# A change to a kernel

A Trainium2 kernel in Tile. Each change is traced through the code before it is run; then its result is given, and at the end why.

## The inputs

From the reference program:

~~~python
D_MODEL = 1024
BATCH = 1
SEQ = 512
DEPTH = 1
CTX_LEN = 256
GRID_W = 64
N_MOD = 6
EPS = 1e-6
LRU_WIDTH = 1024
LRU_BLOCKS = 8
LRU_BLOCK = LRU_WIDTH // LRU_BLOCKS
CONV_WIDTH = 4
CONV_LEFT = 2
LRU_C = 8.0
HG_HEADS = 8
HG_DK = 128
HG_DV = 128
HG_QK_WIDTH = HG_HEADS * HG_DK
HG_V_WIDTH = HG_HEADS * HG_DV
HG_CHUNK = 64
N_EXPERTS = 32
TOP_K = 4
D_FF = 1024
SWIGLU_LIMIT = 7.0
SWIGLU_ALPHA = 1.702
MOE_BLOCK = 128
IN_SIZES = (LRU_WIDTH, LRU_WIDTH, HG_QK_WIDTH, HG_QK_WIDTH, HG_QK_WIDTH, HG_V_WIDTH, HG_V_WIDTH, D_MODEL, D_MODEL)
IN_COLS = sum(IN_SIZES)
kernel_name = "hybrid_rglru_hgrn2_moe_dit_block"
_first_inputs = setup_inputs
_narrow_inputs = setup_inputs
~~~

The reference program's inputs, by name, type and shape:

~~~text
x: float32 [1, 512, 1024]
c: float32 [1, 1024]
ctx: float32 [1, 256, 1024]
c_ctx: float32 [1024]
ada_w: float32 [1, 1024, 6144]
ada_b: float32 [1, 6144]
norm1_g: float32 [1, 1024]
norm2_g: float32 [1, 1024]
w_in: float32 [1, 1024, 9216]
lru_conv_w: float32 [1, 4, 1024]
lru_conv_b: float32 [1, 1024]
lru_wa: float32 [1, 2, 8, 128, 128]
lru_ba: float32 [1, 2, 8, 128]
lru_wx: float32 [1, 2, 8, 128, 128]
lru_bx: float32 [1, 2, 8, 128]
lru_lam: float32 [1, 2, 1024]
hg_lb_logits: float32 [2, 1024]
hg_norm_g: float32 [1, 128]
w_branch_a: float32 [1, 1024, 1024]
w_branch_b: float32 [1, 1024, 1024]
w_out: float32 [1, 1024, 1024]
router_w: float32 [1, 1024, 32]
router_b: float32 [1, 32]
moe_w1: float32 [1, 32, 1024, 2048]
moe_b1: float32 [1, 32, 2048]
moe_w2: float32 [1, 32, 1024, 1024]
moe_b2: float32 [1, 32, 1024]
final_g: float32 [1024]
~~~

## The kernel

This version passes the check below. Parts that the changes do not touch are left out, as marked.

~~~python
from contextlib import ExitStack
import concourse.bass as bass
import concourse.tile as tile
from concourse import mybir
from concourse.masks import make_identity
F32 = mybir.dt.float32
F32R = mybir.dt.float32r
BF16 = mybir.dt.bfloat16
F16 = mybir.dt.float16
I32 = mybir.dt.int32
U8 = mybir.dt.uint8
AF = mybir.ActivationFunctionType
OP = mybir.AluOpType
AX = mybir.AxisListType
PSUM = bass.MemoryType.PSUM
P = 128
D = 1024
KT = D // P
T = 512
TT = T // P
C = 256
CT = C // P
H = 8
E = 32
EPS = 1e-6
GELU_C = 0.7978845608028654
TRASH = 4 * T
XS = 1024.0
GS = 16384.0
WA = 7
WL = 9
UG = 4
ET = mybir.EngineType
MAN = {ET.PE, ET.DVE, ET.Activation, ET.SP}
KS = 6
NG = 2
LU = 1
UI = 2
LD = 2
def body(ctx, tc, a, out, dbg):
    nc = tc.nc
    V, S, G, PE = nc.vector, nc.scalar, nc.gpsimd, nc.tensor
    def pool(stack, name, bufs=1, **kw):
        return stack.enter_context(tc.tile_pool(name=name, bufs=bufs, reuse_waits="tile", **kw))
    cst = pool(ctx, "cst")
    ident = cst.tile([P, P], F32, name="ident")
    make_identity(nc, ident)
    ones = cst.tile([P, P], F32, name="ones")
    V.memset(ones, 1.0)
    epsc = cst.tile([P, 1], F32, name="epsc")
    V.memset(epsc, EPS)
    vecT = cst.tile([P, P], F32, name="vecT")
    sT = cst.tile([P, KT, 2], F32, name="sT")
    mod01 = cst.tile([P, 2, KT, 2], F32, name="mod01")
    scA = cst.tile([P, KT, 2], F32, name="scA")
    ngh = cst.tile([P, 1], F32, name="ngh")
    lbT = cst.tile([P, H], F32, name="lbT")
    omT = cst.tile([P, H], F32, name="omT")
    c2T = cst.tile([P, H], F32, name="c2T")
    lp = cst.tile([P, 16], F32, name="lp")
    ln = cst.tile([P, 16], F32, name="ln")
    bah = cst.tile([P, 32], F32, name="bah")
    m3T = cst.tile([P, KT], F32, name="m3T")
    m4T = cst.tile([P, KT], F32, name="m4T")
    n2T = cst.tile([P, KT], F32, name="n2T")
    mrow = [cst.tile([P, 512], F32, name=f"mrow{i}") for i in range(2)]
    lbd = tc.dram_tile([2, D], F32, name="lbd")
    bd = tc.dram_tile([96, 3 * D], BF16, name="bd")
    def rstd(r, q, v):
        S.activation(q, v, AF.Sqrt, scale=1.0 / D, bias=epsc)
        V.tensor_scalar(v, v, 1.0 / D, EPS, op0=OP.mult, op1=OP.add)
        V.reciprocal(r, q)
        V.scalar_tensor_tensor(q, r, r, v, op0=OP.mult, op1=OP.mult)
        V.tensor_scalar(q, q, -0.5, 1.5, op0=OP.mult, op1=OP.add)
        V.tensor_mul(r, r, q)
    def split(dst, src, tmp):
        for i in range(len(dst)):
            S.copy(dst[i], src)
            if i < len(dst) - 1:
                V.tensor_sub(tmp, src, dst[i])
                src = tmp
    pre = ExitStack()
    yst = ExitStack()
    wp = pool(pre, "wp", side="right")
    psA = pool(pre, "psA", 4, space=PSUM)
    psB = pool(pre, "psB", 4, space=PSUM)
    def bank(p=None, name="aux"):
        return (p or psB).tile([P, 512], F32, name=name)
    ybp = pool(yst, "ybp")
    yb = [ybp.tile([P, T], F32, name="yb", bufs=KT) for _ in range(KT)]
    hst = ExitStack()
    hp = pool(hst, "hp", side="right")
    hT = [hp.tile([P, KT, T], F32R, name=f"hT{i}") for i in range(2)]
    hcst = ExitStack()
    hcp = pool(hcst, "hcp", side="right")
    hcT = [hcp.tile([P, KT, C], F32R, name=f"hcT{i}") for i in range(2)]
    def wpiece(src, shape=None, scale=None):
        raw = wp.tile([P, 512], F32, name="w_raw", bufs=4)
        nc.sync.dma_start(raw if shape is None else raw.rearrange("p (s c) -> p s c", s=shape), src)
        if scale is not None:
            G.tensor_mul(raw, raw, scale)
        hi = wp.tile([P, 512], F32R, name="w_hi", bufs=4)
        lo = wp.tile([P, 512], F32R, name="w_lo", bufs=4)
        S.copy(hi, raw)
        V.tensor_sub(lo, raw, hi.bitcast(F32))
        return hi, lo
    def mm3(acc, l, r, first, last):
        for i, (x, y) in enumerate(((l[0], r[0]), (l[0], r[1]), (l[1], r[0]))):
            PE.matmul(acc, x, y, start=first and i == 0, stop=last and i == 2)
    w_in = a["w_in"][0].rearrange("r (s c) -> r s c", c=D)
    def projection(cols, act, n=4, ctx_cols=0, tform=False, shape=None, ps=psA):
        accs = [bank(ps, "acc" if ps is psA else "aux") for _ in range(n)]
        caccs = [bank() for _ in range(CT)] if ctx_cols else []
        def step(k, w=None, between={}):
            w = w or wpiece(cols(k), shape)
            f, l = k == 0, k == KT - 1
            for c in range(n):
                cs = slice(c * P, (c + 1) * P)
                if tform:
                    mm3(accs[c], [h[:, k, cs] for h in act], w, f, l)
                else:
                    mm3(accs[c], [x[:, cs] for x in w], [h[k] if type(h) is list else h[:, k, :] for h in act], f, l)
                for g in between.get(c, ()):
                    g()
            for c in range(len(caccs)):
                mm3(caccs[c], [h[:, k, c * P:(c + 1) * P] for h in hcT], w, f, l)
        return accs, caccs, step
    def project(*args, **kw):
        accs, caccs, step = projection(*args, **kw)
        for k in range(KT):
            step(k)
        return accs, caccs
    def win(s, c0):
        return lambda k: w_in[k * P:(k + 1) * P, s, c0:c0 + 512]
    with ExitStack() as st:
        s1 = pool(st, "s1")
        vec0 = s1.tile([16, P], F32, name="vec0")
        vec1 = s1.tile([24, P], F32, name="vec1")
        vec = s1.tile([P, P], F32, name="vec")
        V.memset(vec[0:32, :], 0.0)
        r8 = lambda ap: ap.rearrange("(k p) -> k p", p=P)
        xt = [s1.tile([P, D], F32, name=f"xt{t}") for t in range(TT + CT)]
        nc.sync.dma_start(vec0[0:8, :], r8(a["c"][0]))
        S.dma_start(vec0[8:16, :], r8(a["c_ctx"]))
        nc.sync.dma_start(xt[0], a["x"][0, 0:P, :])
        G.dma_start(vec1[0:8, :], r8(a["norm1_g"][0]))
        G.dma_start(vec1[8:24, :], r8(a["ada_b"][0, 0:2 * D]))
# ... lines 148 to 157 left out
        for t in range(1, TT):
            nc.sync.dma_start(xt[t], a["x"][0, t * P:(t + 1) * P, :])
        adv = a["ada_w"][0].rearrange("r (m q c) -> r m q c", m=6, q=4)
        aw = {}
        def ada(q):
            for k in range(KT):
                aw[q, k] = s1.tile([P, 2, 256], F32, name="aw", bufs=16)
                nc.sync.dma_start(aw[q, k], adv[k * P:(k + 1) * P, 0:2, q])
        ada(0)
        man = ExitStack()
        man.enter_context(tc.manual_schedule(engines=MAN))
        S.activation(lp[:, 0:1], epsc, AF.Tanh)
        pv = bank()
        PE.transpose(pv[:, :16], vec0, ident[:16, :16])
        V.tensor_copy(vecT[:, :16], pv[:, :16])
        th = s1.tile([P, 16], F32, name="th16")
        S.activation(th, vecT[:, 0:16], AF.Tanh, scale=0.5)
        S.activation(lp[:, 0:1], epsc, AF.Sqrt)
        V.scalar_tensor_tensor(th, th, 1.0, vecT[:, 0:16], op0=OP.add, op1=OP.mult)
        V.tensor_scalar_mul(sT.rearrange("p k s -> p s k"), th.rearrange("p (s k) -> p s k", s=2), 0.5)
        sz = s1.tile([P, KT, 32], F32, name="sz")
        V.memset(sz, 0.0)
        V.tensor_copy(sz[:, :, 0:2], sT)
        abT = s1.tile([P, 2, KT], F32, name="abT")
        ssq = s1.tile([P, TT + CT], F32, name="ssq")
        rst = s1.tile([P, TT + CT], F32, name="rst")
        nrq = s1.tile([P, TT + CT], F32, name="nrq")
        junk = s1.tile([P, D], F32, name="junk")
        xT = s1.tile([P, KT, T], F32, name="xT")
        cT = s1.tile([P, KT, C], F32, name="cT")
        mrs = [s1.tile([P, P], F32, name=f"mr{i}") for i in range(2)]
        def squares(t):
            S.activation(junk, xt[t], AF.Square, accum_out=ssq[:, t:t + 1])
        def rows(t):
            v, q, r = ssq[:, t:t + 1], nrq[:, t:t + 1], rst[:, t:t + 1]
            rstd(r, q, v)
            V.tensor_scalar_mul(xt[t], xt[t], r)
        def turned(t, dst):
            for h in range(2):
                pt = bank()
                for k in range(4):
                    PE.transpose(pt[:, k * P:(k + 1) * P], xt[t][:, (4 * h + k) * P:(4 * h + k + 1) * P], ident)
                (S.copy if h else V.tensor_copy)(dst[:, 4 * h:4 * h + 4, :], pt.rearrange("p (k t) -> p k t", k=4))
        def summed(q):
            pm = bank()
            for k in range(KT):
                for j in range(4):
                    PE.matmul(pm[32 * j:32 * j + 32, :P], sz[:, k, :], aw[q, k][:, j // 2, j % 2 * P:j % 2 * P + P],
                              start=k == 0, stop=k == KT - 1, tile_position=(0, 32 * j))
            V.tensor_copy(mrs[q % 2], pm[:, :P])
        def modulation(q):
            pt = bank()
            PE.transpose(pt[:, :P], mrs[q % 2], ident)
            ks = slice(2 * q, 2 * q + 2)
            V.tensor_add(mod01[:, :, ks, :], pt[:, :P].rearrange("p (m k r) -> p m k r", m=2, k=2)[..., 0:2],
                         abT[:, :, ks, None].to_broadcast([P, 2, 2, 2]))
            V.scalar_tensor_tensor(scA[:, ks, :], mod01[:, 1, ks, :], 1.0,
                                   vecT[:, 16 + 2 * q:18 + 2 * q, None].to_broadcast([P, 2, 2]), op0=OP.add, op1=OP.mult)
        def modulate(q, s):
            src, dst = ((xT, hT), (cT, hcT))[s]
            for k in range(2 * q, 2 * q + 2):
                A_, B_ = scA[:, k, s:s + 1], mod01[:, 0, k, s:s + 1]
                tm = s1.tile([P, T], F32, name="tm", bufs=2)[:, :src.shape[-1]]
                S.activation(dst[0][:, k, :], src[:, k, :], AF.Identity, scale=A_, bias=B_)
                V.tensor_scalar(tm, src[:, k, :], A_, B_, op0=OP.mult, op1=OP.add)
                V.tensor_sub(dst[1][:, k, :], tm, dst[0][:, k, :].bitcast(F32))
        vproj = [projection(win(5, 0), hT, ctx_cols=512, tform=True)]
        ws = {}
        def fetch(*ks):
            for k in ks:
                ws[k] = wpiece(win(5, 0)(k))
        def context():
            for t in range(CT):
                turned(TT + t, cT[:, :, t * P:(t + 1) * P])
            modulate(0, 1)
        def quarter(q):
            modulation(q)
            modulate(q, 0)
            modulate(q, 1)
        for t in range(TT + 2):
# ... lines 238 to 240 left out
            if t == TT:
                pv = bank()
                PE.transpose(pv[:, :24], vec1, ident[:24, :24])
                V.tensor_copy(vecT[:, 16:24], pv[:, :8])
                V.tensor_copy(abT.rearrange("p m k -> p (m k)"), pv[:, 8:24])
            if t >= 2:
                turned(t - 2, xT[:, :, (t - 2) * P:(t - 1) * P])
        fetch(0)
        summed(0)
# ... lines 250 to 252 left out
        for t in range(CT):
            nc.sync.dma_start(xt[TT + t], a["ctx"][0, t * P:(t + 1) * P, :])
        ada(1)
        for t in range(CT):
            squares(TT + t)
            rows(TT + t)
        step = vproj[0][2]
        step(0, ws[0], {3: [context]})
        for q in range(1, 4):
            fetch(2 * q)
            step(2 * q - 1, ws[2 * q - 1], {1: [lambda: summed(q)], 3: [lambda: quarter(q)]})
            fetch(2 * q + 1)
            if q < 3:
                ada(q + 1)
            step(2 * q, ws[2 * q])
        step(KT - 1, ws[KT - 1])
        V.tensor_scalar_mul(ngh, ngh, 0.5)
# ... lines 270 to 274 left out
        e2 = s1.tile([P, 2, H], F32, name="e2")
        lg = vecT[:, 112:128].rearrange("p (l g) -> p l g", l=2)
        mx = s1.tile([P, H], F32, name="mx")
# ... lines 278 to 287 left out
        z = s1.tile([P, 16], F32, name="z16")
        ss = s1.tile([P, 16], F32, name="ss16")
        lam = vecT[:, 64:80]
        S.activation(z, lam, AF.Abs)
        S.activation(z, z, AF.Exp, scale=-1.0 / 64)
# ... lines 293 to 304 left out
        V.scalar_tensor_tensor(lp, lp, 2.0, z, op0=OP.mult, op1=OP.add)
# ... lines 306 to 313 left out
    with ExitStack() as st:
        hg = pool(st, "hg")
        v = hg.tile([P, TT, D], F32, name="v")
        vc = hg.tile([P, CT, D], F32, name="vc")
        bm = [hg.tile([P, T], F32, name=f"bm{d}") for d in range(2)]
        tri = [hg.tile([P, P], U8, name=f"tri{d}") for d in range(2)]
        trn = [hg.tile([P, P], F32R, name=f"trn{d}") for d in range(2)]
        onr = hg.tile([P, P], F32R, name="onr")
        V.tensor_copy(onr, ones)
        sb = [[hg.tile([P, T], F32, name=f"sb{d}{i}") for i in range(2)] for d in range(2)]
# ... lines 324 to 326 left out
        with ExitStack() as s2:
            lt = pool(s2, "lt")
            for d in range(2):
                V.memset(bm[d], 1.0)
                V.memset(bm[d].rearrange("p (b c) -> p b c", c=P)[:, :, (0, P - 1)[d]:(0, P - 1)[d] + 1], 0.0)
                tf = lt.tile([P, P], F32, name="tf")
# ... lines 333 to 335 left out
                tf = lt.tile([P, P], F32, name="tf")
# ... lines 337 to 344 left out
        bq = l3.tile([96, 3 * D], BF16, name="bq")
        for c0 in range(0, 3 * D, 512):
            bt = l3.tile([E, 512], F32, name="bt")
            bu = l3.tile([E, 512], F32, name="bu")
# ... lines 349 to 354 left out
        for half, (accs, caccs, step) in enumerate(vproj):
# ... lines 356 to 366 left out
        def head(p, hh, u, k, q2, sg, S0):
# ... lines 368 to 371 left out
            for d in range(2):
# ... lines 373 to 375 left out
                gb = hw.tile([P, T], F32, name="gb")
# ... lines 377 to 381 left out
                Bt = hw.tile([P, T], F32, name="Bt")
                At = hw.tile([P, T], F32, name="At")
                Ot = hw.tile([P, TT, 2, 64], F32, name="Ot")
                Kt = hw.tile([P, T], F32, name="Kt")
                Gt = hw.tile([P, T], F32, name="Gt")
                eg = hw.tile([P, TT], F32, name="eg")
# ... lines 388 to 431 left out
                kt = hw.tile([P, 3 * P], F32, name="kt")
# ... lines 433 to 437 left out
                for i, b in enumerate(order):
# ... lines 439 to 442 left out
                    if i < 3:
                        sn = hw.tile([P, P], F32, name="sn", bufs=4)
                        V.scalar_tensor_tensor(sn, st_, eg[:, b:b + 1], up[:, i * P:(i + 1) * P], op0=OP.mult, op1=OP.add)
                        st_ = sn
            sq = hw.tile([P, T], F32, name="sq")
# ... lines 448 to 454 left out
            if "o" in dbg:
                od = hw.tile([P, T], F32, name="od")
                V.tensor_copy(od, o)
                nc.sync.dma_start(dbg["o"][:, h, :], od)
        for p in range(H // 2):
            accs, caccs = project(lambda k: w_in[k * P:(k + 1) * P, 3:5, p * 256:p * 256 + 256], hT, ctx_cols=512, shape=2)
            u = hg.tile([P, 4, T], F32, name="u")
            kk = hg.tile([P, 4, T], F32, name="kk")
# ... lines 463 to 470 left out
            uc = hg.tile([P, CT, 512], F32, name="uc")
            kc = hg.tile([P, CT, 512], F32, name="kc")
            lb = hg.tile([P, 2, 256], F32, name="lb")
# ... lines 474 to 476 left out
            ul = [hg.tile([P, CT, 512], F32R, name=f"ul{i}", tag=("q2", "sg")[i]) for i in range(2)]
# ... lines 478 to 506 left out
            S0 = hg.tile([P, 4, P], F32, name="S0")
# ... lines 508 to 511 left out
            q2 = hg.tile([P, 2, T], F32, name="q2")
            sg = hg.tile([P, 2, T], F32, name="sg")
# ... lines 514 to 522 left out
    def halves(y, own, name, p):
        hi, lo = [], []
        for k in range(KT):
            hi.append((own if k else p).tile([P, T], F32R, name=name if k else "yhi", **({"bufs": KT} if k else {})))
            lo.append(p.tile([P, T], F32R, name="ylo", bufs=KT))
            S.copy(hi[k], y[k])
            V.tensor_sub(lo[k], y[k], hi[k].bitcast(F32))
        return hi, lo
    yap = pool(yst, "yap")
    ya = [yap.tile([P, T], F32, name="ya", bufs=KT) for _ in range(KT)]
    mp = pool(yst, "mp")
    thm = [mp.tile([P, KT, T], F32, name=f"thm{i}") for i in range(2)]
    mw = thm[0].rearrange("p k t -> p (k t)").rearrange("p (n c) -> p n c", c=D)
    def modulation(i):
        load = lambda n: G.dma_start(mw[:, 2 + n % 2], a["ada_w"][0, n % KT * P:(n % KT + 1) * P, (2 + 2 * i + n // KT) * D:][:, :D])
        load(0)
        load(1)
        for n in range(2 * KT):
            h, k, w = n // KT, n % KT, mw[:, 2 + n % 2]
            G.tensor_mul(w if k else mw[:, h], w, sT[:, k, 0:1].to_broadcast([P, D]))
            if k:
                G.tensor_add(mw[:, h], mw[:, h], w)
            if n + 2 < 2 * KT:
                load(n + 2)
    def modulated(i):
        pm = bank()
        for j in range(4):
            r = slice(32 * j, 32 * j + 1)
            PE.matmul(pm[r, :], ones[:, 0:1], mw[:, j // 2, j % 2 * 512:j % 2 * 512 + 512], start=True, stop=True,
                      tile_position=(0, 32 * j))
            V.tensor_add(mrow[i][r, :], mrow[i][r, :], pm[r, :])
    with ExitStack() as st:
        rg = pool(st, "rg")
        W = C + T
        us = []
        modulation(0)
        for half in range(2):
            accs, caccs = project(win(0, half * 512), hT, ctx_cols=512)
            axc = rg.tile([P, CT, 512], F32, name="axc", tag=("mt", "it")[half])
            for t in range(CT):
                (S.copy if t % 2 else V.tensor_copy)(axc[:, t, :], caccs[t])
            for c in range(4):
# ... lines 565 to 568 left out
                u = rg.tile([P, W], F32, name="ru", bufs=8)
# ... lines 570 to 580 left out
        def lru(g):
            u = us[g]
            wg = rg.tile([P, 2, 2, P], F32, name="wg", bufs=2)
            for i, n in enumerate(("lru_wa", "lru_wx")):
                nc.sync.dma_start(wg[:, i], a[n][0, :, g].rearrange("d i j -> i d j"))
            wh = [rg.tile([P, 2, 2, P], F32R, name=f"wh{i}") for i in range(2)]
            S.copy(wh[0], wg)
            V.tensor_sub(wh[1], wg, wh[0].bitcast(F32))
            uh = rg.tile([P, 2, W], F32R, name="uh", tag="hs")
            S.copy(uh[:, 0], u)
            V.tensor_sub(uh[:, 1], u, uh[:, 0].bitcast(F32))
            rt = rg.tile([P, 2, W], F32, name="rt")
            it = rg.tile([P, 2, W], F32, name="it")
            mt = rg.tile([P, 2, W], F32, name="mt")
            for d in range(2):
                pc = bank()
                pl = [bank() for _ in range(2)]
                for i in range(2):
                    wi = [x[:, i, d, :] for x in wh]
                    mm3(pl[i], wi, [uh[:, j, C:] for j in range(2)], True, True)
                    mm3(pc[:, i * C:(i + 1) * C], wi, [uh[:, j, :C] for j in range(2)], True, True)
                for i, x in enumerate((rt, it)):
                    b_ = bah[:, i * 16 + d * 8 + g:i * 16 + d * 8 + g + 1]
                    S.activation(x[:, d, C:], pl[i], AF.Tanh, scale=0.5, bias=b_)
                    S.activation(x[:, d, :C], pc[:, i * C:(i + 1) * C], AF.Tanh, scale=0.5, bias=b_)
                V.scalar_tensor_tensor(it[:, d], it[:, d], 1.0, u, op0=OP.add, op1=OP.mult)
                s_, n_ = (x[:, d * 8 + g:d * 8 + g + 1] for x in (lp, ln))
                S.activation(mt[:, d], rt[:, d], AF.Tanh, scale=s_, bias=s_)
                S.activation(rt[:, d], rt[:, d], AF.Exp, scale=n_, bias=n_)
                a2 = rg.tile([P, W], F32, name="a2")
                V.tensor_mul(a2, rt[:, d], rt[:, d])
                V.scalar_tensor_tensor(mt[:, d], a2, 1.0, mt[:, d], op0=OP.add, op1=OP.mult)
            S.activation(mt, mt, AF.Sqrt, scale=0.25)
            hs = rg.tile([P, 2, W], F32, name="hs")
            for d in range(2):
                V.tensor_mul(it[:, d], it[:, d], mt[:, d])
                a_, b_, h_ = rt[:, d], it[:, d], hs[:, d]
                if d == 0:
                    V.tensor_tensor_scan(h_, a_, b_, 0.0, op0=OP.mult, op1=OP.add)
                else:
                    rc, rl = slice(C - 1, None, -1), slice(None, C - 1, -1)
                    V.tensor_tensor_scan(h_[:, rc], a_[:, rc], b_[:, rc], 0.0, op0=OP.mult, op1=OP.add)
                    V.tensor_tensor_scan(h_[:, rl], a_[:, rl], b_[:, rl], h_[:, 0:1], op0=OP.mult, op1=OP.add)
            V.tensor_add(ya[g], hs[:, 0, C:], hs[:, 1, C:])
        def merge_gate(i, half, ps=psA):
            accs, _ = project(win(7 + i, half * 512), hT, ps=ps)
            for c in range(4):
                S.activation(thm[i][:, half * 4 + c, :], accs[c], AF.Tanh, scale=0.5)
        def branch_gate(half):
            accs, _ = project(win(1, half * 512), hT)
            for c in range(4):
                g = half * 4 + c
                x = accs[c]
                t1 = rg.tile([P, T], F32, name="ge1", bufs=2)
                S.activation(t1, x, AF.Square)
                V.tensor_scalar(t1, t1, GELU_C * 0.044715, GELU_C, op0=OP.mult, op1=OP.add)
                V.tensor_mul(t1, t1, x)
                S.activation(t1, t1, AF.Tanh)
                V.scalar_tensor_tensor(t1, t1, 1.0, x, op0=OP.add, op1=OP.mult)
                V.scalar_tensor_tensor(ya[g], t1, 0.5, ya[g], op0=OP.mult, op1=OP.mult)
        def branch(i, half, y, ps=psA):
            w, th = (("w_branch_a", thm[0]), ("w_branch_b", thm[1]))[i]
            accs, _ = project(lambda k: a[w][0, k * P:(k + 1) * P, half * 512:half * 512 + 512], y, ps=ps)
            for c in range(4):
                j = half * 4 + c
                V.scalar_tensor_tensor(th[:, j, :], th[:, j, :], 1.0, accs[c], op0=OP.add, op1=OP.mult)
        def second():
            for i, dst in ((0, m3T), (1, m4T)):
                pt = bank()
                for c in range(4):
                    PE.transpose(pt[:, c * P:(c + 1) * P], mrow[i][:, c * P:(c + 1) * P], ident)
                pv = pt.rearrange("p (c j r) -> p j c r", c=4, j=4)
                for hf in range(2):
                    V.tensor_copy(dst[:, 4 * hf:4 * hf + 4], pv[:, (2, 0)[i] + hf, :, 0])
            V.scalar_tensor_tensor(m4T, m4T, 1.0, n2T, op0=OP.add, op1=OP.mult)
        for g in range(8):
# ... lines 657 to 672 left out
        merge_gate(0, 1, psB)
        if "ya" in dbg:
            for k in range(KT):
                nc.sync.dma_start(dbg["ya"][:, k], ya[k])
    hst.close()
    op_ = pool(pre, "op", side="right")
    mg = [op_.tile([P, KT, T], F32R, name=f"mg{i}") for i in range(2)]
    m2b = op_.tile([P, D], F32, name="m2b")
    rw = op_.tile([P, KT, E], F32, name="rw")
    rb = op_.tile([P, E], F32, name="rb")
    for hf in range(2):
        G.partition_broadcast(m2b[:, hf * 512:(hf + 1) * 512], mrow[0][32 * hf:32 * hf + 1, :], channels=P)
    G.tensor_scalar_mul(m2b, m2b, 0.5)
    S.dma_start(rw, a["router_w"][0].rearrange("(k p) e -> p k e", p=P))
    S.dma_start(rb, a["router_b"].to_broadcast([P, E]))
    with ExitStack() as st:
        bp = pool(st, "bp")
        yz = halves(ya, yap, "ya", bp)
        for half in range(2):
            branch(0, half, yz)
            for j in range(half * 4, half * 4 + 4):
                V.tensor_add(thm[0][:, j, :], thm[0][:, j, :], thm[1][:, j, :])
                S.copy(mg[0][:, j, :], thm[0][:, j, :])
                V.tensor_sub(mg[1][:, j, :], thm[0][:, j, :], mg[0][:, j, :].bitcast(F32))
        pt = bank()
        for k in range(KT):
            PE.matmul(pt[:, :E], m3T[:, k:k + 1].to_broadcast([P, P]), rw[:, k, :], start=k == 0, stop=k == KT - 1)
        V.tensor_add(rb, rb, pt[:, :E])
        V.tensor_mul(rw, rw, m4T[:, :, None].to_broadcast([P, KT, E]))
        V.tensor_scalar_mul(m4T, m4T, 1.0 / XS)
    yst.close()
    mo = pool(ctx, "mo")
    bases = [mo.tile([P, 2, D], F32, name=f"x{i}") for i in range(2)]
    base = [bases[t // 2][:, t % 2, :] for t in range(TT)]
    hp2 = [mo.tile([P, TT, D], F16, name=f"hp{i}") for i in range(2)]
    v8 = mo.tile([P, TT, 8], F32, name="v8")
    o4 = mo.tile([P, TT, 4, E], F32, name="o4")
    m5g = mo.tile([P, 256], F32, name="m5g")
    L = mo.tile([P, TT, E], F32, name="L")
    info = mo.tile([P, TT, E, 5], F16, name="info")
    pos = mo.tile([P, TT, E], F32, name="pos")
    cnt = mo.tile([1, E + 1], I32, name="cnt")
    more = mo.tile([1, E], I32, name="more")
    bp = mo.tile([96, 3 * D], BF16, name="bp")
    sel = mo.tile([96, E], BF16, name="sel")
    acc = tc.dram_tile([TRASH + P, 256], F32, name="acc")
    av = acc[0:TRASH, :].rearrange("(t p g) c -> t p (g c)", p=P, g=4)
    V.memset(sel, 0.0)
    for i in range(3):
        G.affine_select(out=sel[32 * i:32 * i + 32, :], in_=ones[32 * i:32 * i + 32, :E], pattern=[[-1, E]], base=0,
                        channel_multiplier=1, compare_op=OP.is_equal, fill=0.0)
    moe = ExitStack()
    ek = pool(moe, "ek", 2)
    early = pool(moe, "early")
    places = [(early, f"w{i}") for i in range(WA)]
    def place_w(shape):
        p, n = places[0]
        places.append(places.pop(0))
        return p.tile(shape, F32, name=n, tag=n)
    def w1(e, k):
        w = place_w([P, 2 * D])
        for i in range(2):
            nc.sync.dma_start(w[:, i * D:(i + 1) * D], a["moe_w1"][0, e, k * P:(k + 1) * P, i * D:(i + 1) * D])
        return w
    def w2(e, k):
        w = place_w([P, 2, D])
        for i in range(2):
            nc.sync.dma_start(w[:, i, :], a["moe_w2"][0, e, (2 * k + i) * P:(2 * k + i + 1) * P, :])
        return w
    parts = [(f, e, k) for e in range(E) for f, n in ((w1, KT), (w2, KT // 2)) for k in range(n)]
    held = []
    def load(n):
        for _ in range(min(n, len(parts))):
            f, e, k = parts[0]
            del parts[0]
            held.append(f(e, k))
    def weights(n):
        load(n + len(places) - UG - len(held))
        ws = held[:n]
        del held[:n]
        return ws
    if True:
        wk = ek
        zt = wk.tile([P, 256], F32, name="zt", tag="at1", bufs=1)
        V.memset(zt, 0.0)
        G.dma_start(acc[TRASH:, :], zt)
        m5h = [wk.tile([P, 512], F32, name="m5h", tag=n, bufs=1) for n in ("og", "oh2")]
        for hf in range(2):
            G.partition_broadcast(m5h[hf], mrow[1][64 + 32 * hf:65 + 32 * hf, :], channels=P)
        for g in range(4):
            V.tensor_scalar_mul(m5g[32 * g:32 * g + 32, :], m5h[g // 2][32 * g:32 * g + 32, 256 * (g % 2):][:, :256], 0.5 / GS)
        io32 = wk.tile([P, E], F32, name="io32", tag="gr", bufs=1)
        G.iota(io32, [[1, E]], base=0, channel_multiplier=0, allow_small_or_imprecise_dtypes=True)
        onesb = wk.tile([P, P], BF16, name="onesb", tag="at2", bufs=1)
        V.memset(onesb, 1.0)
        before = wk.tile([P, P], BF16, name="before", tag="at3", bufs=1)
        G.affine_select(out=before, in_=onesb, pattern=[[1, P]], base=0, channel_multiplier=-1,
                        compare_op=OP.is_gt, fill=0.0)
        for t in range(TT):
            S.dma_start(base[t], a["x"][0, t * P:(t + 1) * P, :])
        S.dma_start(bp, bd)
        i8 = wk.tile([P, TT, 8], mybir.dt.uint32, name="i8", tag="at0", bufs=1)
        mkb = wk.tile([P, TT, E], BF16, name="mkb", tag="ht4", bufs=1)
        pw = [[bank(*((psA, "acc") if t < 2 else (psB, "aux"))) for hf in range(2)] for t in range(TT)]
        wos = {}
        def wout(t, hf, k):
            mm3(pw[t][hf], [m[:, k, t * P:(t + 1) * P] for m in mg], wos[k, hf], k == 0, k == KT - 1)
        for k in range(KT):
            for hf in range(2):
                hs_ = slice(hf * 512, (hf + 1) * 512)
                wos[k, hf] = wpiece(a["w_out"][0, k * P:(k + 1) * P, hs_], scale=m2b[:, hs_])
                if (2 * k + hf) % 2 == 1 and len(held) < WA:
                    load(1)
                if k < KS:
                    for t in range(TT):
                        wout(t, hf, k)
        def rest(t):
            for hf in range(2):
                for k in range(KS, KT):
                    wout(t, hf, k)
                hs_ = slice(hf * 512, (hf + 1) * 512)
                V.tensor_add(base[t][:, hs_], base[t][:, hs_], pw[t][hf])
            S.dma_start(av[t], base[t])
        h2T, rs = {}, {}
        def turned(t):
            var = wk.tile([P, 2], F32, name="var")
            for hf in range(2):
                hs_ = slice(hf * 512, (hf + 1) * 512)
                sq = wk.tile([P, 512], BF16, name="sq", tag="hg", bufs=2)
                S.activation(sq, base[t][:, hs_], AF.Square, accum_out=var[:, hf:hf + 1])
                pt = bank(*((psA, "acc") if t < 2 else (psB, "aux")))
                for k in range(4):
                    PE.transpose(pt[:, k * P:(k + 1) * P], base[t][:, hf * 512 + k * P:hf * 512 + (k + 1) * P], ident)
                if t < TT - 1:
                    h2T[t, hf] = wk.tile([P, 512], F32, name="h2T", tag=("og", "oh2")[t % 2] if hf else "ht0", bufs=2 - hf)
                elif hf == 0:
                    last = wk.tile([P, 2, 512], F32, name="h2L", tag="oh5", bufs=1)
                    h2T[t, 0], h2T[t, 1] = last[:, 0], last[:, 1]
                S.copy(h2T[t, hf], pt)
            v, q, r, rx = (wk.tile([P, 1], F32, name=n) for n in ("rv", "rq", "rs", "rx"))
            V.tensor_add(v, var[:, 0:1], var[:, 1:2])
            rstd(r, q, v)
            V.tensor_scalar_mul(rx, r, XS)
            rs[t] = r, rx
            if "x1" in dbg:
                nc.sync.dma_start(dbg["x1"][t * P:(t + 1) * P, :], base[t])
        def route(t):
            r = rs[t][0]
            pl = bank(psA, "acc")
            for k in range(KT):
                PE.matmul(pl[:, :E], h2T[t, k // 4][:, k % 4 * P:(k % 4 + 1) * P], rw[:, k, :], start=k == 0,
                          stop=k == KT - 1)
            V.scalar_tensor_tensor(L[:, t, :], pl[:, :E], r, rb, op0=OP.mult, op1=OP.add)
            V.max(v8[:, t, :], L[:, t, :])
            V.max_index(i8[:, t, :], v8[:, t, :], L[:, t, :])
            V.tensor_tensor(o4[:, t], io32[:, None, :].to_broadcast([P, 4, E]), i8[:, t, 0:4, None].to_broadcast([P, 4, E]),
                            op=OP.is_equal)
            with nc.allow_low_precision("counts up to one"):
                V.tensor_reduce(mkb[:, t, :], o4[:, t].rearrange("p k e -> p e k"), axis=AX.X, op=OP.add)
            pp = bank(psA, "acc")
            for t2 in range(t + 1):
                PE.matmul(pp[:, :E], before if t2 == t else onesb, mkb[:, t2, :], start=t2 == 0, stop=t2 == t)
            V.scalar_tensor_tensor(pos[:, t, :], pp[:, :E], 1.0, mkb[:, t, :], op0=OP.add, op1=OP.mult)
        def pieces(t):
            rx = rs[t][1]
            for hf in range(2):
                hs_ = slice(hf * 512, (hf + 1) * 512)
                S.mul(hp2[0][:, t, hs_], base[t][:, hs_], rx)
                if t == TT - 1:
                    V.scalar_tensor_tensor(hp2[1][:, t, hs_], base[t][:, hs_], rx, hp2[0][:, t, hs_], op0=OP.mult,
                                           op1=OP.subtract)
                    continue
                xh = wk.tile([P, 512], F32, name="xh", tag=("xh", "ht2")[hf], bufs=1)
                if t < NG:
                    G.tensor_mul(xh, base[t][:, hs_], rx.to_broadcast([P, 512]))
                else:
                    V.tensor_scalar_mul(xh, base[t][:, hs_], rx)
                G.tensor_sub(hp2[1][:, t, hs_], xh, hp2[0][:, t, hs_])
        for f, t in ((rest, 0), (rest, 1), (turned, 0), (rest, 2), (turned, 1), (route, 0), (rest, 3), (turned, 2), (pieces, 0),
                     (turned, 3), (route, 1), (pieces, 1), (route, 2), (pieces, 2), (route, 3), (pieces, 3)):
            f(t)
        if "logits" in dbg:
            nc.sync.dma_start(dbg["logits"].rearrange("(a p) e -> p a e", p=P), L)
    pre.close()
    with moe as st:
        late = [pool(st, f"late{n}", side="right") for n in (3, 4)]
        places[:0] = [(p, f"v{n}{i}") for p, n in zip(late, (3, 4)) for i in range(n)] + [(mo, f"x{i}") for i in range(2)]
        ps = pool(st, "ps", 2, space=PSUM)
        B = 32
        NB = 5
        iota = ek.tile([P, P * NB], F16, name="iota", bufs=1)
        G.iota(iota, [[B, NB], [0, 4], [1, B]], base=1, channel_multiplier=0, allow_small_or_imprecise_dtypes=True)
        pid4 = ek.tile([P, 1], F32, name="pid4", bufs=1)
        G.iota(pid4, [[0, 1]], base=0, channel_multiplier=4, allow_small_or_imprecise_dtypes=True)
        tr0 = ek.tile([P, 1], F32, name="tr0", bufs=1)
        gp = ek.tile([P, 1], F32, name="gp", bufs=1)
        G.iota(tr0, [[0, 1]], base=TRASH, channel_multiplier=1, allow_small_or_imprecise_dtypes=True)
        for g in range(4):
            V.memset(gp[B * g:B * g + B, :], float(g))
        V.tensor_sub(gp, gp, tr0)
        GR = [slice(B * g, B * g + B) for g in range(4)]
        def gates():
            ex = ek.tile([P, TT, 4], F32, name="ex", bufs=1)
            V.tensor_sub(ex, v8[:, :, 0:4], v8[:, :, 0:1].to_broadcast([P, TT, 4]))
            S.activation(ex, ex, AF.Exp)
            og = ek.tile([P, TT, 4, E], F32, name="og", bufs=1)
            den = ek.tile([P, TT, 1], F32, name="den", bufs=1)
# ... lines 880 to 884 left out
            Gd = ek.tile([P, TT, E], F32, name="Gd", bufs=1)
# ... lines 886 to 889 left out
            gr = ek.tile([P, TT, E], F32, name="gr", bufs=1)
            V.tensor_scalar_mul(o4[:, :, 0], Gd, GS)
            split([info[:, :, :, 2 + i] for i in range(3)], o4[:, :, 0], gr)
        def rows(nb):
            hts = [ek.tile([P, KT, B * min(2, nb - b)], F32, name=f"ht{b}", bufs=1 if b else 2) for b in range(0, nb, 2)]
            ats = [ek.tile([P, 256], F32, name=f"at{b}", bufs=1) for b in range(nb)]
            return hts, ats, ek.tile([P, nb], I32, name=f"idx{nb}", bufs=3), ek.tile([P, nb], F32, name=f"gv{nb}", bufs=3)
        def part(hts, b):
            return hts[b // 2][:, :, B * (b % 2):B * (b % 2) + B]
        def pick(nb, sel_pos):
            oh = ek.tile([P, TT, nb * P], F16, name=f"oh{nb}", bufs=1)
            for t in range(TT):
                V.tensor_scalar(oh[:, t], iota[:, :nb * P], sel_pos(t), None, op0=OP.is_equal)
            return oh
        def gather(oh, b, ht):
            n = ht.shape[-1]
            slots = oh.rearrange("p t (b g s) -> p t b g s", g=4, s=B)[:, :, b:b + n // B, 0]
            pg = ps.tile([P, KT, n], F32, name="aux")
            for k in range(KT):
                for t in range(TT):
                    for i in range(2):
                        PE.matmul(pg[:, k, :], hp2[i][:, t, k * P:(k + 1) * P], slots[:, t],
                                  start=t == 0 and i == 0, stop=t == TT - 1 and i == 1)
            V.tensor_mul(ht, pg, m4T[:, :, None].to_broadcast([P, KT, n]))
            V.tensor_add(ht, ht, m3T[:, :, None].to_broadcast([P, KT, n]))
        def place(e, oh, b0, nb, idx, gv):
            pi = ps.tile([P, nb, 5], F32, name="pi", bufs=1)
            for b in range(nb):
                for t in range(TT):
                    PE.matmul(pi[:, b, :], oh[:, t, P * (b0 + b):P * (b0 + b) + P], info[:, t, e, :],
                              start=t == 0, stop=t == TT - 1)
            tt = ek.tile([P, nb], F32, name=f"tt{nb}")
            V.tensor_scalar(tt, pi[:, :, 1], gp, tr0, op0=OP.mult, op1=OP.add)
            V.tensor_add(idx[:, b0:b0 + nb], tt, pi[:, :, 0])
            V.tensor_reduce(gv[:, b0:b0 + nb], pi[:, :, 2:5], axis=AX.X, op=OP.add)
        def up(e, k, w, ht, q):
            of = lambda x, g: x.rearrange("p (i g c) -> p g i c", g=4, c=64)[:, g]
            for g in range(4):
                if k == 0:
                    PE.matmul(q[GR[g], :], sel[:, e:e + 1].to_broadcast([96, B]), of(bp[:, :2 * D], g), start=True, stop=False,
                              tile_position=(0, B * g))
                PE.matmul(q[GR[g], :], ht[:, k, :], of(w, g), start=False, stop=k == KT - 1, tile_position=(0, B * g))
        def swiglu(q, at):
            qv = q.rearrange("p (j two) -> p j two", two=2)
            hg, th, hu = (ek.tile([P, 256], F32, name=n) for n in ("hg", "th", "hu"))
            V.tensor_scalar_min(hg, qv[:, :, 0], 7.0)
            S.activation(th, hg, AF.Tanh, scale=0.851)
            V.tensor_scalar(hu, qv[:, :, 1], 7.0, -7.0, op0=OP.min, op1=OP.max)
            V.scalar_tensor_tensor(hu, hu, 1.0, hg, op0=OP.add, op1=OP.mult)
            V.scalar_tensor_tensor(hu, th, 1.0, hu, op0=OP.add, op1=OP.mult)
            V.transpose(at, hu)
        def down(e, k, w, at, y):
            for g in range(4):
                if k == 0:
                    PE.matmul(y[GR[g], :], sel[:, e:e + 1].to_broadcast([96, B]), bp[:, 2 * D + g * 256:][:, :256],
                              start=True, stop=False, tile_position=(0, B * g))
                PE.matmul(y[GR[g], :], at[:, k * B:(k + 1) * B], w[:, g * 256:(g + 1) * 256],
                          start=False, stop=k == KT - 1, tile_position=(0, B * g))
        def put(y, idx, gv):
            yo = ek.tile([P, 256], F32, name="yo", bufs=8)
            V.scalar_tensor_tensor(yo, y, gv, m5g, op0=OP.mult, op1=OP.mult)
            G.indirect_dma_start(out=acc, out_offset=bass.IndirectOffsetOnAxis(ap=idx, axis=0),
                                 in_=yo, in_offset=None, compute_op=OP.add)
        def picked(e):
            return pick(NB, lambda t: pos[:, t, e:e + 1])
        load(WL)
        def counted():
            pn = ps.tile([P, 512], F32, name="r", bufs=3)
            for t in range(TT):
                PE.matmul(pn[:, :E], onesb, mkb[:, t, :], start=t == 0, stop=t == TT - 1)
            V.tensor_copy(cnt[:, :E], pn[0:1, :E])
            V.tensor_reduce(cnt[:, E:E + 1], pn[0:1, :E], axis=AX.X, op=OP.max)
            mf = wk.tile([1, 2, E], F32, name="mf", tag="th", bufs=2)
            V.tensor_scalar(mf[:, 0], pn[0:1, :E], 64.0, None, op0=OP.is_gt)
            for b in range(3, 5):
                V.tensor_scalar(mf[:, 1], pn[0:1, :E], 32.0 * b, None, op0=OP.is_gt)
                V.tensor_add(mf[:, 0], mf[:, 0], mf[:, 1])
            V.tensor_copy(more, mf[:, 0])
        with tc.manual_schedule(engines={ET.PE}):
            nxt, oh = rows(NB), picked(0)
            gather(oh, 0, nxt[0][0])
            counted()
        cv = nc.values_load_multi_w_load_instructions(more[0:1, 0:E], min_val=0, max_val=NB - 2)[1]
        def more_of(e, *engines):
            return tc.Switch({x: cv[e] for x in engines}, NB - 1)
        def both(steps, f, lead):
            for i in range(len(steps) + lead):
                if i < len(steps):
                    f(steps[i], 0)
                if i >= lead:
                    f(steps[i - lead], 1)
        with tc.manual_schedule(engines={ET.PE}):
            gates()
            for e in range(E):
                hts, ats, idx, gv = nxt
                qs = [ps.tile([P, 512], F32, name="q") for _ in range(2)]
                qs += [ps.tile([P, 512], F32, name="r", bufs=3) for _ in range(NB - 2)]
                for k in range(0, KT, UG):
                    ws = weights(UG)
                    one = lambda i, b: up(e, k + i, ws[i], part(hts, b), qs[b])
                    if k == 0:
                        both(range(UG - UI), one, 0)
                        for n in more_of(e, ET.PE, ET.DVE):
                            for b in range(2, 2 + n, 2):
                                gather(oh, b, hts[b // 2])
# ... lines 995 to 1002 left out
                        if e + 1 < E:
                            oh = picked(e + 1)
                    else:
                        both(range(UG), one, LU)
                        for n in more_of(e, ET.PE):
                            for b in range(2, 2 + n):
                                for i in range(UG):
                                    one(i, b)
                for b in range(2):
                    swiglu(qs[b], ats[b])
                for n in more_of(e, ET.DVE, ET.Activation):
                    for b in range(2, 2 + n):
                        swiglu(qs[b], ats[b])
# ... lines 1016 to 1019 left out
                ys = [ps.tile([P, 256], F32, name="q") for b in range(2)]
                ys += [ps.tile([P, 256], F32, name="r", bufs=3) for _ in range(NB - 2)]
                ws = weights(KT // 2)
                one = lambda j, b: down(e, j, ws[j // 2][:, j % 2, :], ats[b], ys[b])
                both(range(KT), one, LD)
                for n in more_of(e, ET.PE):
                    for b in range(2, 2 + n):
                        for j in range(KT):
                            one(j, b)
                for b in range(2):
                    put(ys[b], idx[:, b:b + 1], gv[:, b:b + 1])
                for n in more_of(e, ET.DVE, ET.Pool):
                    for b in range(2, 2 + n):
                        put(ys[b], idx[:, b:b + 1], gv[:, b:b + 1])
        LAST = B * NB
        with tc.If(nc.values_load(cnt[0:1, E:E + 1], min_val=0, max_val=T) > LAST):
            for e in range(E):
                ce = nc.values_load(cnt[0:1, e:e + 1], min_val=0, max_val=T)
                with tc.If(ce > LAST):
                    left = ek.tile([P, TT], F32, name="left", bufs=1)
                    V.tensor_scalar_add(left, pos[:, :, e], -float(LAST))
                    with tc.For_i(0, (ce - (LAST - 2 * B + 1)) // (2 * B), 1):
# ... lines 1042 to 1046 left out
                        qs = [ps.tile([P, 512], F32, name="q") for _ in range(2)]
# ... lines 1048 to 1053 left out
                        ys = [ps.tile([P, 256], F32, name="q") for _ in range(2)]
# ... lines 1055 to 1061 left out
        fg = ek.tile([P, D], F32, name="fg", tag="oh5", bufs=1)
# ... lines 1063 to 1067 left out
        for t in range(TT):
            sq = ek.tile([P, D], BF16, name="sq", tag="og", bufs=1)
            v, q, r = (ek.tile([P, 1], F32, name=n) for n in ("rv", "rq", "rs"))
# ... lines 1071 to 1074 left out
INS = ["x", "c", "ctx", "c_ctx", "ada_w", "ada_b", "norm1_g", "norm2_g", "w_in", "lru_conv_w", "lru_conv_b",
       "lru_wa", "lru_ba", "lru_wx", "lru_bx", "lru_lam", "hg_lb_logits", "hg_norm_g", "w_branch_a", "w_branch_b",
       "w_out", "router_w", "router_b", "moe_w1", "moe_b1", "moe_w2", "moe_b2", "final_g"]
def kernel(**inputs):
# ... lines 1079 to 1083 left out
    for name in INS:
        x = np.ascontiguousarray(inputs[name])
        arrays[f"in_{name}_dram"] = x
        args[name] = nc.dram_tensor(f"in_{name}_dram", x.shape, mybir.dt.from_np(x.dtype), kind="ExternalInput").ap()
    out = nc.dram_tensor("out_0_dram", (1, T, D), F32, kind="ExternalOutput").ap()
# ... lines 1089 to 1093 left out
~~~

## The check

Each version is built for the chip and then run in the instruction-level simulator with its race detector on. The run must end, and the outputs must be finite and agree with the reference within bounds. A version can fail by a data race, a semaphore race, a deadlock, NaN or inf, wrong values, a read of memory that it has not written, or a refusal by the build. The simulator fills memory that was never written with NaN and refuses most reads of bytes that still belong to an earlier tile. Tile gives a tile its slot at its first write; tiles of one tag take their slots in the order in which the code first writes them, while other ready work may be reordered; a deadlock over slots is found when the kernel is built.

## Change 1, to the kernel above

~~~diff
--- before.py
+++ after.py
@@ -68,6 +68,8 @@
     bd = tc.dram_tile([96, 3 * D], BF16, name="bd")
     def rstd(r, q, v):
         S.activation(q, v, AF.Sqrt, scale=1.0 / D, bias=epsc)
+        newton(r, q, v)
+    def newton(r, q, v):
         V.tensor_scalar(v, v, 1.0 / D, EPS, op0=OP.mult, op1=OP.add)
         V.reciprocal(r, q)
         V.scalar_tensor_tensor(q, r, r, v, op0=OP.mult, op1=OP.mult)
@@ -786,20 +788,27 @@
                 if k < KS:
                     for t in range(TT):
                         wout(t, hf, k)
+        h2T, rs, pl = {}, {}, {}
         def rest(t):
             for hf in range(2):
                 for k in range(KS, KT):
                     wout(t, hf, k)
+        def residual(t):
+            for hf in range(2):
                 hs_ = slice(hf * 512, (hf + 1) * 512)
                 V.tensor_add(base[t][:, hs_], base[t][:, hs_], pw[t][hf])
             S.dma_start(av[t], base[t])
-        h2T, rs = {}, {}
+        def square(t):
+            rs[t] = [wk.tile([P, 1], F32, name=n) for n in ("rv", "rq", "rs", "rx")]
+            sq = wk.tile([P, D], BF16, name="sq", tag="xh", bufs=1)
+            S.activation(sq, base[t], AF.Square, accum_out=rs[t][0])
+            S.activation(rs[t][1], rs[t][0], AF.Sqrt, scale=1.0 / D, bias=epsc)
+        def scale(t):
+            v, q, r, rx = rs[t]
+            newton(r, q, v)
+            V.tensor_scalar_mul(rx, r, XS)
         def turned(t):
-            var = wk.tile([P, 2], F32, name="var")
             for hf in range(2):
-                hs_ = slice(hf * 512, (hf + 1) * 512)
-                sq = wk.tile([P, 512], BF16, name="sq", tag="hg", bufs=2)
-                S.activation(sq, base[t][:, hs_], AF.Square, accum_out=var[:, hf:hf + 1])
                 pt = bank(*((psA, "acc") if t < 2 else (psB, "aux")))
                 for k in range(4):
                     PE.transpose(pt[:, k * P:(k + 1) * P], base[t][:, hf * 512 + k * P:hf * 512 + (k + 1) * P], ident)
@@ -809,48 +818,49 @@
                     last = wk.tile([P, 2, 512], F32, name="h2L", tag="oh5", bufs=1)
                     h2T[t, 0], h2T[t, 1] = last[:, 0], last[:, 1]
                 S.copy(h2T[t, hf], pt)
-            v, q, r, rx = (wk.tile([P, 1], F32, name=n) for n in ("rv", "rq", "rs", "rx"))
-            V.tensor_add(v, var[:, 0:1], var[:, 1:2])
-            rstd(r, q, v)
-            V.tensor_scalar_mul(rx, r, XS)
-            rs[t] = r, rx
-            if "x1" in dbg:
-                nc.sync.dma_start(dbg["x1"][t * P:(t + 1) * P, :], base[t])
-        def route(t):
-            r = rs[t][0]
-            pl = bank(psA, "acc")
+        def logits(t):
+            pl[t] = bank(psA, "acc")
             for k in range(KT):
-                PE.matmul(pl[:, :E], h2T[t, k // 4][:, k % 4 * P:(k % 4 + 1) * P], rw[:, k, :], start=k == 0,
+                PE.matmul(pl[t][:, :E], h2T[t, k // 4][:, k % 4 * P:(k % 4 + 1) * P], rw[:, k, :], start=k == 0,
                           stop=k == KT - 1)
-            V.scalar_tensor_tensor(L[:, t, :], pl[:, :E], r, rb, op0=OP.mult, op1=OP.add)
+        def experts(t):
+            V.scalar_tensor_tensor(L[:, t, :], pl[t][:, :E], rs[t][2], rb, op0=OP.mult, op1=OP.add)
             V.max(v8[:, t, :], L[:, t, :])
             V.max_index(i8[:, t, :], v8[:, t, :], L[:, t, :])
             V.tensor_tensor(o4[:, t], io32[:, None, :].to_broadcast([P, 4, E]), i8[:, t, 0:4, None].to_broadcast([P, 4, E]),
                             op=OP.is_equal)
             with nc.allow_low_precision("counts up to one"):
                 V.tensor_reduce(mkb[:, t, :], o4[:, t].rearrange("p k e -> p e k"), axis=AX.X, op=OP.add)
+        def ranks(t):
             pp = bank(psA, "acc")
             for t2 in range(t + 1):
                 PE.matmul(pp[:, :E], before if t2 == t else onesb, mkb[:, t2, :], start=t2 == 0, stop=t2 == t)
             V.scalar_tensor_tensor(pos[:, t, :], pp[:, :E], 1.0, mkb[:, t, :], op0=OP.add, op1=OP.mult)
-        def pieces(t):
-            rx = rs[t][1]
+        def head(t):
+            S.mul(hp2[0][:, t, :], base[t], rs[t][3])
+        def remainder(t):
+            rx = rs[t][3]
+            if t == TT - 1:
+                V.scalar_tensor_tensor(hp2[1][:, t, :], base[t], rx, hp2[0][:, t, :], op0=OP.mult, op1=OP.subtract)
+                return
             for hf in range(2):
                 hs_ = slice(hf * 512, (hf + 1) * 512)
-                S.mul(hp2[0][:, t, hs_], base[t][:, hs_], rx)
-                if t == TT - 1:
-                    V.scalar_tensor_tensor(hp2[1][:, t, hs_], base[t][:, hs_], rx, hp2[0][:, t, hs_], op0=OP.mult,
-                                           op1=OP.subtract)
-                    continue
-                xh = wk.tile([P, 512], F32, name="xh", tag=("xh", "ht2")[hf], bufs=1)
+                xh = wk.tile([P, 512], F32, name="xh", tag=("hu", "ht2")[hf], bufs=2 - hf)
                 if t < NG:
                     G.tensor_mul(xh, base[t][:, hs_], rx.to_broadcast([P, 512]))
                 else:
                     V.tensor_scalar_mul(xh, base[t][:, hs_], rx)
                 G.tensor_sub(hp2[1][:, t, hs_], xh, hp2[0][:, t, hs_])
-        for f, t in ((rest, 0), (rest, 1), (turned, 0), (rest, 2), (turned, 1), (route, 0), (rest, 3), (turned, 2), (pieces, 0),
-                     (turned, 3), (route, 1), (pieces, 1), (route, 2), (pieces, 2), (route, 3), (pieces, 3)):
-            f(t)
+        order = """rest 0, residual 0, square 0, rest 1, scale 0, residual 1, turned 0, square 1, head 0, rest 2, scale 1,
+                   remainder 0, logits 0, residual 2, turned 1, square 2, experts 0, scale 2, rest 3, head 1, ranks 0,
+                   logits 1, residual 3, remainder 1, turned 2, square 3, experts 1, scale 3, turned 3, ranks 1, logits 2,
+                   head 2, experts 2, ranks 2, logits 3, head 3, remainder 2, experts 3, remainder 3, ranks 3"""
+        fs = dict(rest=rest, residual=residual, square=square, scale=scale, turned=turned, logits=logits, experts=experts,
+                  ranks=ranks, head=head, remainder=remainder)
+        with tc.manual_schedule(engines={ET.PE, ET.DVE, ET.Activation, ET.Pool}):
+            for step in order.split(","):
+                f, t = step.split()
+                fs[f](int(t))
         if "logits" in dbg:
             nc.sync.dma_start(dbg["logits"].rearrange("(a p) e -> p a e", p=P), L)
     pre.close()
~~~

### Trace

1. The diff, hunk by hunk.
 - `rstd` keeps its Sqrt; the Vector tail becomes `newton(r, q, v)`.
 - `rest` loses the residual add and the store to `av[t]`; `residual` takes them (PSUM `pw[t]`, `base[t]`).
 - `square` is one activation over [P, D], junk output `sq` in tag `xh`, one slot. Tags `rv`, `rq`, `rs`, `rx` keep two slots each. `var` disappears, and so does `sq` from tag `hg`.
 - `turned` keeps only transposes and copies.
 - `route` becomes `logits`, `experts` and `ranks`; `pl` becomes a dict of banks.
 - `pieces` becomes `head` and `remainder`; `xh` moves from tags `xh`/`ht2` to `hu` (two slots) and `ht2` (one slot).
 - A string order runs under `tc.manual_schedule` for PE, DVE, Activation and Pool. The `x1` debug store is gone.

2. Does the order string parse and cover everything? `order.split(",")` leaves pieces such as a newline followed by `remainder 0`; `step.split()` strips them to two words. Each of the ten names occurs with 0, 1, 2 and 3, so 40 steps run. `head` and `step` shadow older local names whose uses are finished. `rs`, `pl` and `h2T` are created before the first step.

3. Are the statistics written before they are read? `square(t)` writes rv and rq on ScalarE. `scale(t)` calls `newton(r, q, v)`, which rewrites v, writes r, and then `V.tensor_scalar_mul(rx, r, XS)`. `experts(t)` reads index 2 (r); `head` and `remainder` read index 3 (rx). The squares of all 1024 columns go into one accumulator in place of two added halves, which is mathematically equal.

4. Can two slots hold four sets of statistics? rv and rq of t=2 are first written in `square 2`, after `scale 0`. rs of t=2 is written in `scale 2`, after `experts 0`. rx of t=2 needs `head 0` and `remainder 0` finished, and both precede. At t=3, `scale 3` follows `experts 1`, `head 1` and `remainder 1`. No reader of an old slot stands behind the new writer in the fixed order.

5. PSUM. At the start `pw[0]` and `pw[1]` fill the four `acc` banks and `pw[2]` and `pw[3]` the four `aux` banks. `residual 0` frees two and `residual 1` two more. `turned 0` takes two, `logits 0` a third. `turned 1` takes two: the fourth, and one that `S.copy` of `turned 0` released. `ranks 0` takes another released one. `logits 1` then needs a bank, and `experts 0`, which releases `pl[0]`, comes earlier. Later, `ranks 1`, `logits 2`, `ranks 2`, `logits 3` and `ranks 3` are each preceded by the evacuations they need: `experts 1`, `ranks 1`, `experts 2`, `ranks 2`. For `aux`, `turned 2` follows `residual 2`, and `turned 3` follows `residual 3`. No cycle arises. A matmul and its reader share a bank only in dependency order, and PE groups are closed by `stop` before the read.

6. The transposed rows. Tag `ht0` has two slots; `turned 2` needs the slot of `h2T[0, 0]`, whose last reader, `logits 0`, precedes. Tag `og` goes m5h, then t=0, then t=2, again after `logits 0`. Tag `oh2` holds t=1, and t=3 uses `last` in `oh5`. These close.

7. Scratch tags. `sq` in `xh` needs 1024*2 = 2048 bytes, the old size of that tag. The four squares are ScalarE writers only, in FIFO order. `xh` with hf=1 in `ht2` is written for t=0, 1, 2 in turn, each followed by `G.tensor_sub`, which releases it. With hf=0 it takes `hu`, two slots. GpSimd operands are SBUF only (`base`, `rx`, `hp2`), so no PSUM reaches that engine. In `remainder 3` the Vector op reads SBUF and writes F16 into SBUF, which is legal.

8. Is the in-place `base[t]` store ordered? `S.dma_start(av[t], base[t])` only reads, and every later access in the section reads too. These reads of `base[t]` in SBUF do not conflict.

9. Space, since tag `hu` grows. In `swiglu`, `hu` is [P, 256] F32, 1024 bytes, two slots. Now `xh` of [P, 512] F32 makes it 2048 bytes, so the tag grows by 2048 bytes in all, while `var` gives back about 64. Tag `hg` stays 2*1024, because `swiglu` still needs that, and tag `xh` stays 2048. Net +1984 per partition.
 The w_out phase has cst, mo, ek and early on the left, wp and op on the right. Small tiles count as 32 bytes.
 - cst: ident, ones, vecT 1536; mrow 4096; the remainder 768: 6400.
 - wp: 3*4*2048 = 24576. op: 32768+4096+1024+128 = 38016.
 - mo: 16384+16384+128+2048+1024+512+1280+512+160+128+6144+64 = 44768.
 - early: 7*8192 = 57344.
 - ek: at0..at4 5120; og 2048; oh2 2048; gr 512; ht0 4096, ht2 2048, ht4 1024; oh5 5120; hg 2048, th 2048, hu 4096; xh 2048; yo 8192; iota 1280; Gd 512; statistics 256; small ones (pid4, tr0, gp, ex, den, idx, gv, tt, left) about 800: 43296.
 Total: 6400+24576+38016+44768+57344+43296 = 214400 bytes.

10. Against which limit? The Trainium skill's SBUF page gives 224 KiB active less 16 KiB of descriptor scratch, about 208 KiB, which is 212992 bytes. The new total exceeds it by 1408. The old one was 212416, under it by 576, so the sum agrees with the passing kernel. In the expert phase, wp and op (62592) give way to the late pools (57344), and that total fits; the peak is the w_out phase.

11. Could the growth miss that peak? ek opens before `early` and stays below it, and `hu` is used inside the w_out phase itself at 2048 bytes. `pre.close()` comes only after the section, so wp and op are still open. Uncertain are the small-tile padding, a few bytes in the left-out `gates` lines, and whether the builder's ceiling is exactly 212992. The left-out lines can only add.

12. Weighing. Order, slots, banks and numerics all close: the riskiest reuse is `scale 2` over rs of t=0, closed by `experts 0` standing before it. The one item left open against the change is SBUF space, where the hand sum exceeds the limit by about 1.4 KB. It would be met at build time, before any run. The forecast is a refusal for lack of space, with real doubt about the precise ceiling.

Verdict before the run: the build refuses it (chance of passing: 42 in 100).

### Result

The version was refused by the build.

~~~text
ValueError: Not enough space for pool "early" with 56 kb per partition, max_allocated=0 in MemoryType.SB. There was 54.46875 kb per partition left
  Pool allocated at kernel.py:44
  line 1099, in kernel: with tile.TileContext(nc) as tc, ExitStack() as ctx:
~~~

## Trying a fix

Steps 9 and 10 found it: moving `xh` to tag `hu` adds 2048 bytes. "early" wants 56 kb and finds 54.46875, 1568 bytes short (step 10: 1408). `xh` needs its old tag back, so `sq` goes to `oh5`, idle until `turned 3`.

~~~diff
--- before.py
+++ after.py
@@ -801,5 +801,5 @@
         def square(t):
             rs[t] = [wk.tile([P, 1], F32, name=n) for n in ("rv", "rq", "rs", "rx")]
-            sq = wk.tile([P, D], BF16, name="sq", tag="xh", bufs=1)
+            sq = wk.tile([P, D], BF16, name="sq", tag="oh5", bufs=1)
             S.activation(sq, base[t], AF.Square, accum_out=rs[t][0])
             S.activation(rs[t][1], rs[t][0], AF.Sqrt, scale=1.0 / D, bias=epsc)
@@ -846,5 +846,5 @@
             for hf in range(2):
                 hs_ = slice(hf * 512, (hf + 1) * 512)
-                xh = wk.tile([P, 512], F32, name="xh", tag=("hu", "ht2")[hf], bufs=2 - hf)
+                xh = wk.tile([P, 512], F32, name="xh", tag=("xh", "ht2")[hf], bufs=1)
                 if t < NG:
                     G.tensor_mul(xh, base[t][:, hs_], rx.to_broadcast([P, 512]))
~~~

Tag `hu` shrinks to two slots of 1024 bytes, `xh` stays 2048, and `oh5` already has 5120. The 55776 bytes left become 57824 against 57344, a margin of 480. All four squares precede `turned 3`, whose `h2L` takes `oh5` next, both written by ScalarE. With one `xh` slot each writer waits only for an earlier `G.tensor_sub`. Remaining doubt is a fault in the new fixed order that the space error hid. Chance of passing: 87 in 100.

The patched version passed the check.

The run confirms that the pools now fit and that the fixed order passes with `sq` in `oh5`; it was not run on a chip. It does not measure the forecast's margin of 480 bytes. The patch cures the fault and keeps the split steps and their order. It gives up the second slot of `xh` for `hf` 0, so at t=2 `V.tensor_scalar_mul` waits for the `G.tensor_sub` of `remainder 1`. No other printed place needs mending.

## Why change 1 failed

The rule is Tile's: tiles of one tag share its slots, and each slot has the size of the largest tile. `ek` gives `hu` two slots, so a larger tile there costs its growth twice. Before the change the largest tile in `hu` was the [P, 256] F32 of `swiglu`, and the left pools fitted with 416 bytes to spare while `wp` and `op` were open.

The trace in hindsight. The forecast was right. Steps 9 and 10 decided it, and they hold: the growth of `hu` less the return of `var` passes the limit in the w_out phase. The trace's excess is 160 bytes smaller than the real shortfall. The printed code does not locate that difference: it may lie in the small tiles that step 9 put at "about 800", in tiles of the left-out lines, or in a ceiling slightly different from 212992. Recounted, `cst` 6400, `mo` 44768, `op` 38016 and the sum itself hold. The result settles the doubts of step 11: the padding and unseen tiles did not rescue the version, and a ceiling near 212992 fits. The refused version built no program, so its run said nothing about the order, slots and banks in steps 3 to 8. The patched version keeps the order, the banks and the slots of the statistics and transposed rows, and it passed, which bears those findings out; the scratch tags of step 7 were tested only in their patched form.

To carry over. When a change gives a scratch tile an existing tag, compare its bytes with the largest tile of that tag, multiply the growth by the slots, and add up the phase in which the open pools take the most bytes, here with `wp` and `op` beside `early`.
